# A change to a kernel

A Trainium2 kernel in Tile. Each change is traced through the code before it is run; then its result is given, and at the end why.

## The inputs

From the reference program:

~~~python
D_MODEL = 2048
BATCH = 1
SEQ = 512
DEPTH = 1
HEAD_DIM = 128
D_MIX = D_MODEL
FOX_HEADS = 8
NSA_HEADS = 8
NSA_KV_HEADS = 2
NSA_GROUP = NSA_HEADS // NSA_KV_HEADS
CMP_LEN = 32
CMP_STRIDE = 16
CMP_HIDDEN = 2 * HEAD_DIM
SLC_LEN = 64
SLC_TOPK = 16
WINDOW = 512
Q_BLOCK = 128
D_FF = ((8 * D_MODEL // 3 + 255) // 256) * 256
ROPE_THETA = 10000.0
NORM_EPS = 1e-6
MASK_VALUE = -1e30
SEL_BONUS = 1e6
D_IN = (3 * FOX_HEADS * HEAD_DIM + FOX_HEADS + NSA_HEADS * HEAD_DIM
        + 6 * NSA_KV_HEADS * HEAD_DIM + 3 * NSA_HEADS)
kernel_name = "hymba_fox_nsa_adaln_block"
_drawn_inputs = setup_inputs
def setup_inputs(seed: int = 0) -> dict:
    key = jax.random.key(seed)
    ks = jax.random.split(key, 24)
    f32 = jnp.float32
    nrm = lambda k, shape, s: jax.random.normal(k, shape, f32) * s
    L = DEPTH
    x = jax.random.normal(ks[0], (BATCH, SEQ, D_MODEL), f32)
    c = jax.random.normal(ks[1], (BATCH, D_MODEL), f32)
    offset = jax.random.randint(ks[2], (BATCH, 1), 0, 1024, dtype=jnp.int32)
    positions = offset + jnp.arange(SEQ, dtype=jnp.int32)[None, :]
    return {
        "x": x,
        "c": c,
        "positions": positions,
        "w_ada": nrm(ks[3], (L, D_MODEL, 6 * D_MODEL), 0.5 * D_MODEL ** -0.5),
        "b_ada": nrm(ks[4], (L, 6 * D_MODEL), 0.02),
        "norm_attn": 1.0 + nrm(ks[5], (L, D_MODEL), 0.02),
        "norm_ffn": 1.0 + nrm(ks[6], (L, D_MODEL), 0.02),
        "w_in": nrm(ks[7], (L, D_MODEL, D_IN), D_MODEL ** -0.5),
        "b_fgate": 2.0 + nrm(ks[8], (L, FOX_HEADS), 0.5),
        "cmp_pos": nrm(ks[9], (L, CMP_LEN, HEAD_DIM), 0.02),
        "w_kc1": nrm(ks[10], (L, CMP_LEN * HEAD_DIM, CMP_HIDDEN), (CMP_LEN * HEAD_DIM) ** -0.5),
        "w_kc2": nrm(ks[11], (L, CMP_HIDDEN, HEAD_DIM), CMP_HIDDEN ** -0.5),
        "w_vc1": nrm(ks[12], (L, CMP_LEN * HEAD_DIM, CMP_HIDDEN), (CMP_LEN * HEAD_DIM) ** -0.5),
        "w_vc2": nrm(ks[13], (L, CMP_HIDDEN, HEAD_DIM), CMP_HIDDEN ** -0.5),
        "beta_fox": 1.0 + nrm(ks[14], (L, FOX_HEADS * HEAD_DIM), 0.02),
        "beta_nsa": 1.0 + nrm(ks[15], (L, NSA_HEADS * HEAD_DIM), 0.02),
        "w_out": nrm(ks[16], (L, D_MIX, D_MODEL), D_MIX ** -0.5),
        "w_gate": nrm(ks[17], (L, D_MODEL, D_FF), D_MODEL ** -0.5),
        "w_up": nrm(ks[18], (L, D_MODEL, D_FF), D_MODEL ** -0.5),
        "w_down": nrm(ks[19], (L, D_FF, D_MODEL), D_FF ** -0.5),
        "final_norm": 1.0 + nrm(ks[20], (D_MODEL,), 0.02),
    }
def setup_inputs(seed=0):
    import zlib
    import numpy as np
    out = dict(_drawn_inputs(seed))
    spreads = {}
    factors = {'norm_attn': 8.0,
     'norm_ffn': 8.0,
     'cmp_pos': 8.0,
     'beta_fox': 8.0,
     'beta_nsa': 8.0,
     'final_norm': 2.878}
    for name, (base, spread) in spreads.items():
        noise = np.random.default_rng([zlib.crc32(name.encode()), seed]).standard_normal(out[name].shape)
        drawn = base * np.exp(spread * noise) if base else spread * noise
        out[name] = __import__('jax').numpy.asarray(drawn.astype(out[name].dtype))
    for name, factor in factors.items():
        out[name] = (out[name] * factor).astype(out[name].dtype)
    return out
~~~

## The kernel

This version passes the check below. Parts that the changes do not touch are left out, as marked.

~~~python
from contextlib import ExitStack
import numpy as np
import concourse.bass as bass
import concourse.tile as tile
from concourse import mybir
from concourse._compat import with_exitstack
F32 = mybir.dt.float32
F32R = mybir.dt.float32r
I32 = mybir.dt.int32
AF = mybir.ActivationFunctionType
OP = mybir.AluOpType
AX = mybir.AxisListType
P = 128
T = 512
NT = T // P
D = 2048
ND = D // P
DFF = 5632
HD = 128
FH = 8
# ... lines 21 to 27 left out
R_C, R_D, R_F, R_V = 1.0, 1.0, 1.0, 0.6
SCALE = HD ** -0.5
NCMP = 31
C_QF, C_KF, C_VF, C_FL = 0, 1024, 2048, 3072
# ... lines 32 to 58 left out
def _pi_parts():
    out, rest = [], TWO_PI
    for _ in range(3):
        e = 2.0 ** (np.floor(np.log2(rest)) - 7)
        v = np.floor(rest / e) * e
        out.append(float(v))
        rest -= v
    out.append(float(np.float32(rest)))
    return out
@with_exitstack
def hymba_block(ctx: ExitStack, tc: tile.TileContext, x, c, positions, w_ada, b_ada, norm_attn,
                norm_ffn, w_in, b_fgate, cmp_pos, w_kc1, w_kc2, w_vc1, w_vc2, beta_fox, beta_nsa,
                w_out, w_gate, w_up, w_down, final_norm, cst, out):
    nc = tc.nc
    x, out = x[0], out[0]
    w_ada, w_in, w_out = w_ada[0], w_in[0], w_out[0]
    w_gate, w_up, w_down = w_gate[0], w_up[0], w_down[0]
    w_kc1, w_kc2, w_vc1, w_vc2 = w_kc1[0], w_kc2[0], w_vc1[0], w_vc2[0]
    def pool(stack, name, bufs=1, **kw):
        return stack.enter_context(tc.tile_pool(name=name, bufs=bufs, **kw))
    con = pool(ctx, "con")
    aw = ExitStack()
    act = pool(aw, "act")
    wts = pool(aw, "wts")
    pk = ExitStack()
    ps = pool(pk, "ps", space=bass.MemoryType.PSUM)
    dram = pool(ctx, "dram", space=bass.MemoryType.DRAM)
    n_uid = [0]
    def uid(s):
        n_uid[0] += 1
        return f"{s}_{n_uid[0]}"
    SETS = {"mm": 4, "s": 3, "o": 1}
    BANKS_A = ["mm"] * 4
    BANKS_B = ["s", "s", "s", "o"]
    ctx.enter_context(tc.manual_schedule(engines={mybir.EngineType.SP}))
    def bank(tag, shape=(P, T)):
        return ps.tile(list(shape), F32, tag=tag, name=uid("ps" + tag), bufs=SETS[tag])
    def split_ap(t):
        return t.bitcast(F32)
# ... lines 98 to 101 left out
    md = ExitStack()
    mid = pool(md, "mid")
    st = ExitStack()
    early = pool(st, "early")
    st.enter_context(tc.manual_schedule())
    crow = early.tile([ND, P], F32, name="crow")
# ... lines 108 to 125 left out
    bfg = con.tile([P, FH], F32, name="bfg")
    nc.gpsimd.dma_start(bfg, b_fgate.to_broadcast([P, FH]))
    sl = con.tile([P, ND], F32, name="sl")
    se = con.tile([P, ND], F32, name="se")
    b = bank("o")
    nc.tensor.transpose(b[:, 0:ND], crow, ident[0:ND, 0:ND])
    crow = b[:, 0:ND]
    nc.scalar.activation(se, crow, AF.Exp, scale=-1.0)
# ... lines 134 to 148 left out
    def rows_of(r, tag, s):
        b = bank(tag)
        for t in range(NT):
            nc.tensor.matmul(b[:, t * P:(t + 1) * P], r[:, t:t + 1].to_broadcast([P, P]), ident,
                             start=True, stop=True)
        nc.scalar.copy(s, b)
        return s
    ssq = con.tile([P, NT], F32, name="ssq")
    ssq4 = early.tile([P, NT, 4], F32, name="ssq4")
    xT = early.tile([P, ND, T], F32, name="xT")
    tags = BANKS_A + BANKS_B
    for t in range(NT):
        for g in range(4):
            src = xtok[t, g // 2][:, g % 2, :]
            b = bank(tags[(t * 4 + g) % 8], (P, 4, P))
# ... lines 164 to 176 left out
    b = bank("s")
    nc.tensor.transpose(b[:, 0:P], rows1, ident)
    nc.vector.tensor_copy(vec[:, 0:P], b[:, 0:P])
    b = bank("s")
# ... lines 181 to 184 left out
    beta = vec[:, 128:144]
    fin = vec[:, 144:160]
    posT = vec[:, 160:192]
    rstd1 = rows_of(rstd_of(ssq, D, "rs1"), "mm", early.tile([P, T], F32, name="rstd1"))
    mod = con.tile([P, 96], F32, name="mod")
    spare, n_split = [], [0]
    def load_w(parts, ct, nk=2, extra=None, src=None, width=T, bufs=3):
        return fetch_w(parts, ct, nk, extra, src, width, bufs)()
    def fetch_w(parts, ct, nk=2, extra=None, src=None, width=T, bufs=3):
        pl = src or wts
        wr = pl.tile([P, nk, width], F32, tag="wr", name=uid("wr"), bufs=bufs)
        w = 0
        for part, n in parts:
            nc.sync.dma_start(wr[:, :, w:w + n], part(ct * nk * P, nk))
            w += n
        held = []
        def high():
# ... lines 202 to 206 left out
                wh = pl.tile([P, nk, width], F32R, tag="wh", name=uid("wh"), bufs=2)
                wl = pl.tile([P, nk, width], F32R, tag="wl", name=uid("wl"), bufs=2)
            todo = [(slice(0, w), wr[:, :, 0:w])]
            if extra is not None:
                e = extra[:, ct * nk:(ct + 1) * nk, :]
                todo.append((slice(w, w + e.shape[2]), e))
            held.extend((wh, wl, todo))
# ... lines 214 to 217 left out
        def low(sc, v):
            nc.vector.tensor_tensor(held[1][:, :, sc], v, split_ap(held[0])[:, :, sc], op=OP.subtract)
# ... lines 220 to 227 left out
        def high_now():
            early_high.append(1)
# ... lines 230 to 232 left out
    def cols(wd, c0, n):
        def f(r0, nk):
            return wd[r0:r0 + nk * P, c0:c0 + n].rearrange("(k p) n -> p k n", p=P)
        return (f, n)
    def cols2(wd, c0, step, cnt, n):
        return [cols(wd, c0 + i * step, n) for i in range(cnt)]
    def mm_ws(dst, wh, wl, k, w0, ah, al, first, last):
        w = slice(w0, w0 + P)
        nc.tensor.matmul(dst, wh[:, k, w], ah, start=first, stop=False)
        nc.tensor.matmul(dst, wh[:, k, w], al, start=False, stop=False)
        nc.tensor.matmul(dst, wl[:, k, w], ah, start=False, stop=last)
    def mm_as(dst, wh, wl, ah, al, first, last, **kw):
        nc.tensor.matmul(dst, ah, wh, start=first, stop=False, **kw)
        nc.tensor.matmul(dst, al, wh, start=False, stop=False, **kw)
        nc.tensor.matmul(dst, ah, wl, start=False, stop=last, **kw)
    def gemm(parts, a, nchunk, outs, extra=None, order=None, n_ada=0, n_cmp=0, n_att=0, k0=0, k1=None,
             hook=None, start=0, first=()):
        order = list(range(nchunk)) if order is None else order
        for ct in range(k0 // 2, (nchunk if k1 is None else k1) // 2):
            i = ct - k0 // 2
            wh, wl = first[i]() if i < len(first) else load_w(parts, order[2 * ct] // 2, extra=extra)
            pump(side_ada, n_ada)
            pump(side_cmp, n_cmp if ct > 1 else ct)
            pieces = [x for o in outs for x in bank_pieces(o)]
            for n, piece in enumerate(pieces):
                for k in range(2):
                    i = ct * 2 + k
                    piece(wh, wl, k, a[order[i]], i == start, i == nchunk - 1)
                if 2 * n + 2 in (len(pieces) - len(pieces) % 2, 2 * len(pieces)):
                    att.run(n_att)
            if hook is not None:
                hook(ct)
    def ahead(parts, ct=0, extra=None):
        w = load_w(parts, ct, extra=extra)
        return [lambda: w]
    def bank_pieces(out):
        kind, w0, n, b = out
        def ws(wh, wl, k, ahl, first, last):
            mm_ws(b, wh, wl, k, w0, *ahl, first, last)
        def tok(t):
            ts = slice(t * P, (t + 1) * P)
            def f(wh, wl, k, ahl, first, last):
                ah, al = ahl[0][:, ts], ahl[1][:, ts]
                if kind == "as":
                    mm_as(b[t][:, 0:n], wh[:, k, w0:w0 + n], wl[:, k, w0:w0 + n], ah, al, first, last)
                else:
                    pick = [v[:, k, 0:3 * P].rearrange("p (a b) -> p a b", b=P)[:, 0::2, :]
                            if kind == "as02" else v[:, k, w0:w0 + n] for v in (wh, wl)]
                    mm_as(b[t // 2][:, t % 2, :], pick[0], pick[1], ah, al,
                          first and t % 2 == 0, last, skip_group_check=True)
            return f
        return [ws] if kind == "ws" else [tok(t) for t in range(NT)]
    class Attention:
        def __init__(self):
            self.queue, self.wait, self.pv, self.credit = [], [], None, 0.0
        def step(self):
            if self.pv is not None:
# ... lines 290 to 295 left out
            if self.queue:
                it = self.queue.pop(0)
                it[0]()
                self.wait.append(it)
# ... lines 300 to 311 left out
    side_ada, side_cmp = [], []
    def pump(side, n):
        while n and side:
            try:
                next(side[0])
                n -= 1
            except StopIteration:
                side.pop(0)
    def ada_block(pl, sec, j, width=512, nj=2):
        acc = pl.tile([P, width], F32, tag="acc", name=uid("acc"), bufs=1)
        c0 = sec * D + j * width
        src = w_ada[:, c0:c0 + width].rearrange("(q p) n -> p q n", p=P)
        n = width // P
        for q0 in range(0, ND, nj):
            wr = wts.tile([P, nj, width], F32, tag="wr", name=uid("ad"), bufs=3)
            nc.sync.dma_start(wr, src[:, q0:q0 + nj, :])
            for q in range(nj):
                s = sl[:, q0 + q:q0 + q + 1]
                if q0 + q == 0:
                    nc.vector.tensor_scalar(acc, wr[:, q, :], s, None, op0=OP.mult)
                else:
                    nc.vector.scalar_tensor_tensor(acc, wr[:, q, :], s, acc, op0=OP.mult, op1=OP.add)
            yield
        b = bank("s")
        for i in range(n):
            nc.tensor.matmul(b[:, i:i + 1], acc[:, i * P:(i + 1) * P], one_col, start=True, stop=True,
                             skip_group_check=True)
        m0 = sec * ND + j * n
        nc.vector.tensor_tensor(mod[:, m0:m0 + n], b[:, 0:n], b_mod[:, m0:m0 + n], op=OP.add)
    a_vec = con.tile([P, 2, ND], F32, name="a_vec")
    def scale_vec(which, i0, n):
        s0 = (1 if which == 0 else 4) * ND + i0
        nv = n_attn if which == 0 else n_ffn
        nc.vector.scalar_tensor_tensor(a_vec[:, which, i0:i0 + n], mod[:, s0:s0 + n], 1.0,
                                       nv[:, i0:i0 + n], op0=OP.add, op1=OP.mult)
    def act_tile(name, i):
        h = act.tile([P, T], F32R, tag="ah", name=uid(name + "h"), bufs=ND)
        l = act.tile([P, T], F32R, tag="al", name=uid(name + "l"), bufs=ND)
        return h, l
    def modulate(which, i, src, rb, pl):
        return modulate_b(*modulate_a(which, i, src, rb, pl))
    def modulate_a(which, i, src, rb, pl):
        sh = mod[:, (0 if which == 0 else 3) * ND + i:(0 if which == 0 else 3) * ND + i + 1]
        t = pl.tile([P, T], F32, tag="mt", name=uid("mt"), bufs=2)
        nc.vector.scalar_tensor_tensor(t, src, a_vec[:, which, i:i + 1], rb, op0=OP.mult, op1=OP.mult)
        h, l = act_tile("u", i)
        nc.scalar.activation(h, t, AF.Identity, bias=sh)
        return h, l, t, sh
    def modulate_b(h, l, t, sh):
        nc.vector.scalar_tensor_tensor(l, t, sh, split_ap(h), op0=OP.add, op1=OP.subtract)
        return h, l
    cosT = sinT = None
    def tables():
# ... lines 365 to 371 left out
        for dst, turn in ((sinT, 0.0), (cosT, 0.25)):
# ... lines 373 to 377 left out
            nc.vector.tensor_scalar(kk, kk, MAGIC, None, op0=OP.subtract)
# ... lines 379 to 391 left out
    S0 = [bank(t) for t in BANKS_B]
    S1 = [bank("mm") for _ in range(3)]
    p_qn = [cols(w_in, C_QN, 512)]
    p_cmp = [cols(w_in, C_KC, 512)]
    p_s1 = [cols(w_in, C_KS, 256), cols(w_in, C_KW, 128)]
    part = None
    u = []
    NJ = ND // 2
    HJ = NJ // 2
# ... lines 401 to 406 left out
    def unit(w, k, i, n, m, outs):
        return lambda: bank_pieces(("ws", m * P, P, outs[m]))[0](w[0], w[1], k, u[i], i == 0, i == n - 1)
    def units(w, pr, outs, n):
        return [unit(w, k, 2 * pr + k, n, m, outs) for k in range(2) for m in range(len(outs))]
    def keep_half():
# ... lines 412 to 418 left out
        S0[:] = [bank(t) for t in BANKS_B]
    xsp = dram.tile([ND, P, T], F32, name="xsp")
# ... lines 421 to 428 left out
    tiles, accs, rows, sums, halves, fetched, todo = {}, {}, {}, {}, {}, {}, []
# ... lines 430 to 432 left out
    while step < SLOTS + 8 or todo:
        j, r = divmod(step, 8)
        if j < NJ:
            tiles[step] = early.tile([P, 2, T], F32, tag="adw", name=uid("ad"), bufs=ADW)
            for i, sec in ((0, 1), (1, 0)):
                c0 = sec * D + j * 256
                nc.sync.dma_start(tiles[step][:, :, i * 256:(i + 1) * 256],
                                  w_ada[:, c0:c0 + 256].rearrange("(q p) n -> p q n", p=P)[:, 2 * r:2 * r + 2, :])
# ... lines 441 to 444 left out
        i = AT.get(r, 3) if j < NJ else AT_END.get(r, 3)
        if 1 < j <= NJ and i < len(fetched[j - 1]):
            w = fetched[j - 1][i]()
            halves.setdefault(j - 1, []).append(w)
            pr = 2 * (j - 1 - HJ) + i // 2
            if j > HJ and i != 1:
                todo += units(w, pr, S0, ND)
# ... lines 452 to 464 left out
        if 0 <= n < SLOTS and on_pe(n):
            jj, q = n // 8, 2 * (n % 8) + 1
            first = n == 0 or not on_pe(n - 1)
            if first:
                rows[jj] = bank("mm")
            nc.tensor.matmul(rows[jj], sl[:, q:q + 1].to_broadcast([P, P]), tiles[n][:, 1, :],
                             start=first, stop=not on_pe(n + 1))
# ... lines 472 to 476 left out
        if n is not None:
            jj = n // 8
            sums[jj] = bank("mm")
            for av, one in ((rows.pop(jj), one_col[0:1, :]), (accs.pop(jj), one_col)):
                for i in range(4):
                    nc.tensor.matmul(sums[jj][:, i:i + 1], av[:, i * P:(i + 1) * P], one,
                                     start=one is not one_col and i == 0, stop=one is one_col,
                                     skip_group_check=True)
        n = due(step, 1)
        if n is not None:
            jj = n // 8
            for k2, sec in ((0, 1), (1, 0)):
                m0 = sec * ND + 2 * jj
# ... lines 490 to 496 left out
        if n is not None:
            u.extend([modulate_b(*h) for h in pend])
            jj = n // 8
            if jj == 0:
                halves[0].append(fetched[0][1]())
            if jj < HJ:
                todo += units(halves[jj][0], jj, S0, ND // 2) + units(halves[jj][1], jj, S1, ND)
            if jj == HJ - 1:
                todo.append(keep_half)
        n = due(step, 3 if step < SLOTS else 2)
        if n is not None and n // 8 >= HJ:
            todo += units(halves[n // 8][1], n // 8, S1, ND)
        for _ in range(3 if step >= 8 * HJ + LAGS[3] else 1 + (len(todo) > KEEP)):
# ... lines 510 to 514 left out
        if step == SLOTS + 6:
            z_first = [fetch_w(p_qn, HJ + i) for i in range(3)]
            w = z_first[0]()
            z_first[0] = lambda w=w: w
    for i in range(ND):
        nc.sync.dma_start(xsp[i], xT[:, i, :])
    st.close()
    at = ExitStack()
    pa = pool(at, "pa")
    pb = pool(at, "pb")
    ca = pa.tile([P, K_ALL - K_CM], F32, name="ca")
    cmask, cneg = ca[:, 0:P], ca[:, P:]
    def sc_tile(name):
        return pa.tile([P, T], F32, tag="sc", name=uid(name), bufs=5)
    def pair(tag, bufs, name, shape=(P, T)):
        return (pa.tile(list(shape), F32R, tag=tag + "h", name=uid(name + "h"), bufs=bufs),
                pa.tile(list(shape), F32R, tag=tag + "l", name=uid(name + "l"), bufs=bufs))
    def roped(src, dst, scale, ct, snt, n):
        sw = sc_tile("sw")[:, 0:n]
        r = sc_tile("r")[:, 0:n]
        nc.scalar.activation(sw[0:64], src[64:128], AF.Copy, scale=scale)
        nc.scalar.activation(sw[64:128], src[0:64], AF.Copy, scale=scale)
        nc.vector.scalar_tensor_tensor(r, src, scale, ct, op0=OP.mult, op1=OP.mult)
# ... lines 538 to 541 left out
        nc.vector.tensor_tensor(l, r, split_ap(h), op=OP.subtract)
    def evac_pair(src, dst, scale=None):
        h, l = dst
        if scale is None:
            nc.scalar.copy(h, src)
            nc.vector.tensor_tensor(l, src, split_ap(h), op=OP.subtract)
        else:
            nc.scalar.activation(h, src, AF.Copy, scale=scale)
            nc.vector.scalar_tensor_tensor(l, src, scale, split_ap(h), op0=OP.mult, op1=OP.subtract)
# ... lines 551 to 558 left out
    def v_banks():
        return [bank("mm", (P, 2, 256)) for _ in range(2)]
# ... lines 561 to 565 left out
    def q_tmp(name):
        return pa.tile([P, T], F32, tag="qh", name=uid(name), bufs=6)
    kch = pa.tile([P, 2, 32], F32R, name="kch")
    kcl = pa.tile([P, 2, 32], F32R, name="kcl")
    vch = pa.tile([P, 2, P], F32R, name="vch")
    vcl = pa.tile([P, 2, P], F32R, name="vcl")
    def compress(which, w1, w2d):
        hb = bank("s", (P, 256))
        for s in range(2):
# ... lines 575 to 580 left out
            for g in range(2):
                raw = q_tmp("cr").rearrange("p (l b) -> p l b", b=32)
# ... lines 583 to 587 left out
            for l0 in range(16 * s, 16 * s + 16, 2):
                wr = sc_tile("w1")
                nc.sync.dma_start(wr.rearrange("p (l n) -> p l n", n=256),
                                  w1[l0 * P:(l0 + 2) * P, :].rearrange("(l p) n -> p l n", p=P))
                w = pair("k", 6, "w1")
# ... lines 593 to 601 left out
        ht = pa.tile([P, 2, 2, 32], F32, name=f"ht{which}")
        nc.vector.memset(ht, 0.0)
        g1 = q_tmp("g1")[0:63, 0:256]
        g2 = q_tmp("g2")[0:63, 0:256]
        nc.scalar.copy(g1, hb[0:63])
        nc.vector.tensor_tensor(g2, g1, g1, op=OP.mult)
        nc.vector.tensor_scalar(g2, g2, 0.044715 * GC, GC, op0=OP.mult, op1=OP.add)
        nc.vector.tensor_tensor(g2, g2, g1, op=OP.mult)
        nc.scalar.activation(g2, g2, AF.Tanh)
        nc.vector.tensor_scalar(g2, g2, 1.0, 0.5, op0=OP.add, op1=OP.mult)
        nc.vector.tensor_tensor(g2, g1, g2, op=OP.mult)
        yield
        b = bank("s", (P, 2, 64))
# ... lines 615 to 618 left out
        if which == 0:
            b = bank("s", (P, 2, 32))
            for m in range(2):
                nc.tensor.matmul(b, w2[:, m, :], ht[:, m], start=m == 0, stop=m == 1)
            sw = q_tmp("kcsw")[:, 0:64].rearrange("p (g b) -> p g b", b=32)
            kr = pa.tile([P, 2, 32], F32, name="kcr")
# ... lines 625 to 632 left out
            nc.vector.tensor_tensor(kcl, kr, split_ap(kch), op=OP.subtract)
        else:
            for g in range(2):
                b = bank("s", (P, P))
                for m in range(2):
                    hr = pa.tile([P, 4, 32], F32, tag="hr", name=uid("hr"), bufs=1)
# ... lines 639 to 642 left out
        yield
    def z_qn(g, nxt, **kw):
        Z = [bank("mm") for _ in range(4)]
        gemm([cols(w_in, C_QN + 512 * g, 512)], u, ND, [("ws", i * P, P, Z[i]) for i in range(4)], **kw)
        w = nxt()
        if g == 0:
            for i in range(4):
                nc.vector.tensor_tensor(part[:, i, :], part[:, i, :], Z[i], op=OP.add)
        for i in range(4):
            qn[4 * g + i] = pair("q", 6, "qn")
            roped(part[:, i, :] if g == 0 else Z[i], qn[4 * g + i], SCALE, cosT, sinT, T)
        return w
    wsm = pa.tile([P, T], F32, tag="osum", name="wsm").rearrange("p (k n) -> p k n", n=32)
# ... lines 656 to 662 stand in the diff
    bks = [bank("mm", (P, 288)) for _ in range(NT)]
    gemm(p_v0, u, ND, [("as", 0, 288, bks)], extra=wsm, n_cmp=7, first=w_v0)
    p_v1 = cols2(w_in, C_VS + P, 256, 3, P)
    w_v1 = ahead(p_v1)
    tri = sc_tile("tri")
    nc.sync.dma_start(tri, cst[:, K_TRI:K_TRI + T])
    zsm = pa.tile([P, NT, 32], F32, name="zsm")
    vn = {0: v_tiles()}
    for t in range(NT):
        nc.scalar.copy(zsm[:, t, :], bks[t][:, 256:288])
        evac_pair(bks[t][:, 0:256], (vn[0][0][:, t, :], vn[0][1][:, t, :]))
    lf = pa.tile([P, NT, 8], F32, name="lf")
    la = pa.tile([P, NT, 8], F32, name="la")
    lb = pa.tile([P, NT, 8], F32, name="lb")
    nc.vector.tensor_tensor(lf, zsm[:, :, 0:8], bfg[:, None, :].to_broadcast([P, NT, 8]), op=OP.add)
    nc.scalar.activation(la, lf, AF.Abs)
    nc.scalar.activation(la, la, AF.Exp, scale=-1.0)
    nc.scalar.activation(la, la, AF.Ln, bias=1.0)
    nc.vector.tensor_scalar(lb, lf, 0.0, None, op0=OP.min)
    nc.vector.tensor_tensor(lf, lb, la, op=OP.subtract)
    gate = pa.tile([P, NT, 24], F32, name="gate")
    nc.scalar.activation(gate, zsm[:, :, 8:32], AF.Exp, scale=-1.0)
    nc.vector.tensor_scalar(gate, gate, 1.0, None, op0=OP.add)
    nc.vector.reciprocal(gate, gate)
    b = bank("s")
    for t in range(NT):
        nc.tensor.matmul(b[0:8, t * P:], lf[:, t, :], tri[:, 0:T - t * P],
                         start=t == 0, stop=t == NT - 1)
    cumd = dram.tile([8, 4, T], F32, name="cumd")
    cum = [pa.tile([8, T], F32R, tag="sc", name=f"cum{i}", bufs=5) for i in range(4)]
    nc.scalar.copy(cum[0], b[0:8, :])
    nc.vector.tensor_tensor(cum[1], b[0:8, :], split_ap(cum[0]), op=OP.subtract)
    for i in range(2):
        nc.vector.tensor_scalar(cum[2 + i], split_ap(cum[i]), -1.0, None, op0=OP.mult)
    for i in range(4):
        nc.gpsimd.dma_start(cumd[:, i, :], split_ap(cum[i]))
# ... lines 699 to 705 stand in the diff
        box = {}
        def score(t):
            def f():
                n = (t + 1) * P
                qs = slice(t * P, n)
                s = bank("s")[:, 0:n]
                nc.tensor.matmul(s, qp[0][:, qs], kp[0][:, 0:n], start=True, stop=False)
                nc.tensor.matmul(s, qp[0][:, qs], kp[1][:, 0:n], start=False, stop=False)
                nc.tensor.matmul(s, qp[1][:, qs], kp[0][:, 0:n], start=False, stop=bias is None)
                if bias is not None:
                    L, R, r0 = bias
                    nc.tensor.matmul(s, L[r0:r0 + 4, qs], R[r0:r0 + 4, 0:n], start=False, stop=True)
                nc.vector.tensor_tensor(s[:, qs], s[:, qs], cs[:, K_NEG:K_NEG + P], op=OP.add)
                mx = pa.tile([P, 1], F32, tag="mx", name=uid("mx"), bufs=4)
                ls = pa.tile([P, 1], F32, tag="ls", name=uid("ls"), bufs=4)
# ... lines 721 to 724 left out
                if gcol is not None:
# ... lines 726 to 729 left out
        def flip(t):
            def f():
# ... lines 732 to 734 left out
                tb = bank("s", (P, NT, P))
# ... lines 736 to 739 left out
        def pv():
            if first:
                obank["o"] = bank("o")
                if pre is not None:
                    pre(obank["o"])
            n = 3 * NT
            for i, (vi, pi, k) in enumerate([(vi, 0, k) for k in range(NT) for vi in range(2)]
                                            + [(0, 1, k) for k in range(NT)]):
                nc.tensor.matmul(obank["o"][:, k * P:], vp[vi][:, k, v0:v0 + P],
                                 box["hl"[pi]][:, 4 * k:3 * k + NT, :], start=first and pre is None and i == 0,
                                 stop=pv_done is not None and i == n - 1)
            if pv_done is not None:
                pv_done(obank["o"])
        return [(score(t), flip(t), pv if t == NT - 1 else None) for t in range(NT)]
    def head_out(grp, h):
        def f(ob):
# ... lines 756 to 758 left out
            if h == 0:
                osum[grp] = [pa.tile([P, T], F32, tag="osum", name=f"osum{grp}")]
                nc.scalar.activation(osum[grp][0], ob, AF.Square)
# ... lines 762 to 764 left out
            if grp == 0 and h == FH - 1:
                osum[grp].append(sq)
            else:
                nc.gpsimd.tensor_tensor(osum[grp][0], osum[grp][0], sq, op=OP.add)
        return f
    def sum_rstd(tiles, n, tag, name, b=None):
        b = bank(tag) if b is None else b
        for i, a in enumerate(tiles):
            for t in range(NT):
                nc.tensor.matmul(b[:, t:t + 1], a[:, t * P:(t + 1) * P], one_col, start=i == 0 and t == 0,
                                 stop=i == len(tiles) - 1, skip_group_check=True)
        return rstd_of(b[:, 0:NT], n, name)
    def nsa_items(g):
        box = {}
        def score(t):
            def f():
                qs = slice(t * P, (t + 1) * P)
                sb = bank("s", (P, 4, 32))
# ... lines 783 to 791 left out
                m4 = pa.tile([P, 4], F32, tag="m4", name=uid("m4"), bufs=2)
                nc.vector.tensor_reduce(m4, p, axis=AX.X, op=OP.max)
                nc.vector.tensor_tensor(p, p, m4.unsqueeze(2).to_broadcast([P, 4, 32]), op=OP.subtract)
# ... lines 795 to 803 left out
        def flip(t):
            def f():
# ... lines 806 to 808 left out
                tb = bank("s", (P, P))
# ... lines 810 to 829 left out
    bkk = bank("mm")
    gemm(p_v1, u, ND, [("ws", P, P, bkk), ("as02", 0, 2 * P, bks)], n_ada=1, n_att=R_C, first=w_v1)
    w_q1 = ahead([cols(w_in, C_QN + 512, 512)])
# ... lines 833 to 835 left out
    p_qk = [[cols(w_in, c + 256 * pr, 256) for c in (C_QF, C_KF)] for pr in range(4)]
    w_qk = z_qn(1, lambda: ahead(p_qk[0]), n_ada=1, n_att=R_D, first=w_q1)
# ... lines 838 to 841 left out
    def mix_chunk(src, i, rb):
        (nc.gpsimd if i >= FH or i % 2 else nc.vector).tensor_tensor(src, src, rb, op=OP.mult)
        h, l = act_tile("y", i)
        nc.scalar.activation(h, src, AF.Copy, scale=beta[:, i:i + 1])
        nc.vector.scalar_tensor_tensor(l, src, beta[:, i:i + 1], split_ap(h), op0=OP.mult, op1=OP.subtract)
        y[i] = (h, l)
    def reload(i):
        o = sc_tile("or")
        nc.sync.dma_start(o, osp[i])
        return o
    def mix_nsa():
        while "r" not in rs_n:
            yield
        rb = rows_of(rs_n["r"], "s", q_tmp("rbn"))
        yield
        for h in range(NH):
            mix_chunk(reload(8 + h), 8 + h, rb)
            yield
# ... lines 860 to 866 stand in the diff
        p_vf = [cols(w_in, C_VF + 256 * pr, 256)]
        w_vf = ahead(p_vf)
        qk = []
        for i in range(2):
            q = pair("q", 6, "qf")
            evac_pair(Z[i], q, SCALE)
            k = pair("k", 6, "kf")
            evac_pair(Z[2 + i], k)
            qk.append((q, k))
        bks = v_banks()
        gemm(p_vf, u, ND, [("as2", 0, 256, bks)], n_ada=1, n_att=R_V,
             hook=mix_hook if pr == 3 else None, first=w_vf)
        if pr < 3:
            w_qk = ahead(p_qk[pr + 1])
        vf = v_evac(bks)
        if pr % 2 == 0:
            L = mid.tile([P, T], F32R, tag="cos", name=uid("L"))
            R = mid.tile([P, T], F32R, tag="sin", name=uid("R"))
            nc.vector.memset(split_ap(L), 1.0)
            nc.vector.memset(split_ap(R), 1.0)
            for i in range(4):
                h = 2 * pr + i
                nc.gpsimd.dma_start(split_ap(L)[32 * i:32 * i + 2, :], cumd[h, 0:2, :])
                nc.gpsimd.dma_start(split_ap(R)[32 * i + 2:32 * i + 4, :], cumd[h, 2:4, :])
        if pr == 0:
            att.queue.append((lambda: None,
                              lambda: rs_n.update(r=sum_rstd(osum[1], NH * HD, "s", "rsn")), None))
        for i in range(2):
            h = 2 * pr + i
            att.queue += branch_items(qk[i][0], qk[i][1], vf, i * P, None, (L, R, 32 * (h % 4)),
# ... lines 897 to 918 stand in the diff
    fs = ExitStack()
    ring1 = pool(fs, "ring1", side="right", reuse_waits="tile")
    rs = ExitStack()
    res = pool(rs, "res", side="right", reuse_waits="tile")
    wo = ExitStack()
    pf = sqp = pool(wo, "pf")
    hT = [res.tile([P, T], F32, name=f"hT{i}") for i in range(ND)]
    hsd = [dram.tile([P, T], F32, name=f"hsd{i}") for i in range(ND)]
    def add_sq(src, i, acc, name):
        if i == 0:
            acc["t"] = sqp.tile([P, T], F32, tag="osum", name=name)
            nc.scalar.activation(acc["t"], src, AF.Square)
            return
# ... lines 932 to 935 left out
        else:
            sum_tok(acc, sq, False, i == ND - 1)
    def sum_tok(acc, a, first, last):
        for t in range(NT):
            nc.tensor.matmul(acc["b"][:, t:t + 1], a[:, t * P:(t + 1) * P], one_col, start=first and t == 0,
                             stop=last, skip_group_check=True)
    def res_add(i0, Z, sec, acc, name):
        for m in range(len(Z)):
            i = i0 + m
            nc.vector.scalar_tensor_tensor(hT[i], Z[m], mod[:, sec * ND + i:sec * ND + i + 1], hT[i],
                                           op0=OP.mult, op1=OP.add)
            if acc is not None:
                add_sq(hT[i], i, acc, name)
    KG, NG, HT = ND // 2, DFF // 256, T // 2
# ... lines 950 to 954 left out
    def w_load(s):
        g, k = divmod(s, KG)
        c = slice(g * HT, (g + 1) * HT)
        raw[s] = ring1.tile([P, 4, HT], F32, tag="raw", name=uid("raw"), bufs=6)
        nc.sync.dma_start(raw[s][:, 0:2, :], wu_v[:, :, k, c])
        nc.sync.dma_start(raw[s][:, 2:4, :], wg_v[:, :, k, c])
    def w_sums(s):
        f, t = raw[s], ring1.tile([P, 4, HT], F32, tag="sum", name=uid("sum"), bufs=2)
        nc.vector.tensor_tensor(t[:, 0:2, :], f[:, 1:3, :], f[:, 0:1, :].to_broadcast([P, 2, HT]), op=OP.add)
        nc.vector.tensor_tensor(t[:, 2, :], t[:, 0, :], f[:, 2, :], op=OP.add)
        nc.vector.tensor_tensor(t[:, 3, :], t[:, 2, :], f[:, 3, :], op=OP.add)
        sums[s] = t
    def x_high(s):
        hx[s] = ring1.tile([P, 3, HT], F32R, tag="hx", name=uid("hx"), bufs=3)
        nc.scalar.copy(hx[s], raw[s][:, 1:4, :])
    def x_low(s):
        lx[s] = ring1.tile([P, 3, HT], F32R, tag="lx", name=uid("lx"), bufs=4)
        nc.scalar.activation(lx[s], raw[s][:, 1:4, :], AF.Copy, scale=-1.0)
        nc.gpsimd.dma_start(split_ap(lx[s]), raw[s][:, 1:4, :], accum_op=OP.add)
# ... lines 974 to 976 left out
    def s_split(s):
# ... lines 978 to 980 left out
        nc.vector.tensor_tensor(ls[s], sums[s], split_ap(hs[s]), op=OP.subtract)
    V, tmix, ur = {}, {}, {}
    def u_raw(k):
        ur[k] = []
        for i in (k, k + KG):
            dst = hT[i] if k < 5 else ev.tile([P, T], F32, tag="ev", name=uid("ur"), bufs=6)
            nc.vector.scalar_tensor_tensor(dst, hT[i], a_vec[:, 1, i:i + 1], rb, op0=OP.mult, op1=OP.mult)
            ur[k].append(dst.rearrange("p (a b) -> p a b", b=HT))
    def u_mix(k, eng):
        a, b = ur[k]
        t = ring2.tile([P, 4, HT], F32, tag="tmix", name=uid("tmix"), bufs=2)
        eng.tensor_tensor(t[:, 0, :], a[:, 1, :], a[:, 0, :], op=OP.subtract)
        eng.tensor_tensor(t[:, 3, :], b[:, 1, :], t[:, 0, :], op=OP.subtract)
        eng.tensor_tensor(t[:, 2, :], b[:, 1, :], a[:, 1, :], op=OP.subtract)
        eng.tensor_tensor(t[:, 1, :], t[:, 3, :], b[:, 0, :], op=OP.subtract)
        tmix[k] = t
    def u_split(k):
# ... lines 998 to 1001 left out
        sa, sb = (mod[:, 3 * ND + i:3 * ND + i + 1] for i in (k, k + KG))
        for lo, n, v, sh in ((0, 1, a[:, 0:1, :], sa), (1, 2, b, sb), (3, 2, t[:, 0:2, :], None),
                            (5, 1, t[:, 2:3, :], dsh[:, k:k + 1]), (6, 1, t[:, 3:4, :], sb)):
            d = slice(lo, lo + n)
            if sh is None:
                nc.scalar.copy(h[:, d, :], v)
                nc.vector.tensor_tensor(l[:, d, :], v, split_ap(h)[:, d, :], op=OP.subtract)
            else:
                nc.scalar.activation(h[:, d, :], v, AF.Identity, bias=sh)
                nc.vector.scalar_tensor_tensor(l[:, d, :], v, sh, split_ap(h)[:, d, :], op0=OP.add, op1=OP.subtract)
# ... lines 1012 to 1034 left out
    def evac(g):
        g2, g1, u1, u2 = (ev_tile() for _ in range(4))
        tt = nc.vector.tensor_tensor
        nc.scalar.copy(g2, B["P1"])
        tt(g1, g2, B["P2"], op=OP.add)
        tt(g2, g2, B["P6"], op=OP.subtract)
        tt(u1, g2, B["P7"], op=OP.add)
        tt(g2, g2, B["P5"], op=OP.subtract)
        tt(u2, B["P5"], u1, op=OP.subtract)
        tt(g2, g2, B["P3"], op=OP.add)
        tt(u1, u1, B["P4"], op=OP.add)
        return g, g1, g2, u1, u2
    def glu(g, g1, g2, u1, u2):
        nc.scalar.activation(g1, g1, AF.Silu)
        nc.scalar.activation(g2, g2, AF.Silu)
        nc.vector.scalar_tensor_tensor(u1, u1, -1.0, g1, op0=OP.mult, op1=OP.mult)
        nc.vector.tensor_tensor(u2, u2, g2, op=OP.mult)
# ... lines 1052 to 1086 stand in the diff
    nc.vector.tensor_tensor(dsh, mod[:, 3 * ND + KG:4 * ND], mod[:, 3 * ND:3 * ND + KG], op=OP.subtract)
    r2 = rstd_of(hsum["b"][:, 0:NT], D, "rs2")
# ... lines 1089 to 1096 stand in the diff
    ev = pool(es, "ev", reuse_waits="tile")
    ring2 = pool(us, "ring2", reuse_waits="tile")
    upool = [pool(us, "u0", reuse_waits="tile")]
    ada5, acc5 = {}, {}
    def ada_load(n):
        j, q = divmod(n, 4)
        ada5[n] = ring2.tile([P, 4, HT], F32, tag="tmix", name=uid("ad"), bufs=2)
        c = slice(5 * D + j * HT, 5 * D + (j + 1) * HT)
        nc.sync.dma_start(ada5[n], w_ada[q * T:(q + 1) * T, c].rearrange("(q p) n -> p q n", p=P))
    def ada_add(n, i):
        j, q = n // 4, 4 * (n % 4) + i
        w, s1 = ada5[n][:, i, :], sl[:, q:q + 1]
        if q == 0:
            acc5[j] = ring2.tile([P, HT], F32, tag="acc", name=uid("acc"), bufs=2)
# ... lines 1111 to 1113 left out
    def ada_sum(j):
# ... lines 1115 to 1119 left out
        m0 = 5 * ND + 2 * j
        nc.vector.tensor_tensor(mod[:, m0:m0 + 2], b[:, 0:2], b_mod[:, m0:m0 + 2], op=OP.add)
    rb = ps2.tile([P, T], F32, tag="y", name=uid("py"), bufs=8)
    for t in range(NT):
        nc.tensor.matmul(rb[:, t * P:(t + 1) * P], r2[:, t:t + 1].to_broadcast([P, P]), ident, start=True, stop=True)
    w_sums(3)
# ... lines 1126 to 1133 left out
    for s in range(S):
        g, k = divmod(s, KG)
        if s + 6 < S:
            w_load(s + 6)
        if s + 3 < KG:
            u_raw(s + 3)
            if s + 3 == KG - 1:
                rs.close()
                upool.append(pool(us1, "u1", side="right", reuse_waits="tile"))
# ... lines 1143 to 1148 left out
        if 4 <= s + 3 < S:
            x_low(s + 3)
        if 3 <= s + 2 < S:
            x_high(s + 2)
            if s + 2 > 3:
                w_sums(s + 2)
# ... lines 1155 to 1162 left out
        if k == KG - 1 and s < S - 1:
# ... lines 1164 to 1167 left out
            late.append(lambda e=e: glu(*e))
# ... lines 1169 to 1171 left out
    ft = ExitStack()
    hT = []
# ... lines 1174 to 1176 left out
    hT += [hp.tile([P, T], F32, name=f"hU{i}") for i in range(5)]
    wts = region("wts2")
    pf = region("pf2")
    f_pool = {("h", 0): region("fh0")}
    sqp = region("hp1")
    hT += [sqp.tile([P, T], F32, name=f"hU{i}") for i in range(5, ND)]
# ... lines 1183 to 1190 left out
    def banks4():
        which[0] ^= 1
        return [bank(t) for t in (BANKS_B if which[0] else BANKS_A)]
    def h_tile(i):
        r = pf.tile([P, T], F32, tag="hr", name=uid("hr"), bufs=8)
# ... lines 1196 to 1202 left out
        nc.vector.tensor_tensor(l, r, split_ap(h), op=OP.subtract)
        return h, l
    w_first = [fetch_w([cols(w_down, 0, 512)], 0)]
# ... lines 1206 to 1211 left out
    ms.close()
    kk.close()
    pk = ExitStack()
    ps = pool(pk, "ps3", space=bass.MemoryType.PSUM, reuse_waits="tile")
    a += [h_tile(i) for i in range(6, 12)]
    for p, ph in enumerate(phases):
# ... lines 1218 to 1220 left out
        for g in range(4):
            Z = banks4()
            def hook(ct):
                if p == 0 and ct == 2:
                    for i in range(4 * g, 4 * g + 4):
                        nc.sync.dma_start(hT[i], hsd[i])
                if p == 3 and g == 3 and ct == 2:
                    fsum["b"] = bank("o")
                    sum_tok(fsum, fsum["t"], True, False)
                if nxt and (ct % 2 or nk < 12):
                    b.append(h_tile(nxt.pop(0)))
            gemm([cols(w_down[P * ph[0]:], 512 * g, 512)], a, nk, [("ws", m * P, P, Z[m]) for m in range(4)],
                 hook=hook, first=w_first if p == 0 and g == 0 else ())
            res_add(4 * g, Z, 5, fsum if p == 3 else None, "fsum")
        a = b
    rf = rstd_of(fsum["b"][:, 0:NT], D, "rs3")
    for i in range(ND):
        nc.scalar.activation(hT[i], hT[i], AF.Copy, scale=fin[:, i:i + 1])
    for t in range(NT):
        for g in range(4):
            b = bank(tags[(t * 4 + g) % 8])
            for i in range(4):
                nc.tensor.transpose(b[:, i * P:(i + 1) * P], hT[4 * g + i][:, t * P:(t + 1) * P], ident)
            ot = pf.tile([P, T], F32, tag="hr", name=uid("ot"), bufs=8)
            if g % 2:
                nc.vector.tensor_scalar(ot, b, rf[:, t:t + 1], None, op0=OP.mult)
            else:
                nc.scalar.activation(ot, b, AF.Copy, scale=rf[:, t:t + 1])
# ... lines 1249 to 1252 left out
_INS = ["x", "c", "positions", "w_ada", "b_ada", "norm_attn", "norm_ffn", "w_in", "b_fgate", "cmp_pos",
        "w_kc1", "w_kc2", "w_vc1", "w_vc2", "beta_fox", "beta_nsa", "w_out", "w_gate", "w_up", "w_down",
        "final_norm"]
def kernel(**inputs):
# ... lines 1257 to 1260 left out
    for name in _INS + ["cst"]:
        a = _constants() if name == "cst" else np.ascontiguousarray(inputs[name])
        arrays[f"in_{name}_dram"] = a
        args.append(nc.dram_tensor(f"in_{name}_dram", a.shape, mybir.dt.from_np(a.dtype),
                                   kind="ExternalInput").ap())
    args.append(nc.dram_tensor("out_0_dram", (1, T, D), F32, kind="ExternalOutput").ap())
# ... lines 1267 to 1270 left out
~~~

## The check

Each version is built for the chip and then run in the instruction-level simulator with its race detector on. The run must end, and the outputs must be finite and agree with the reference within bounds. A version can fail by a data race, a semaphore race, a deadlock, NaN or inf, wrong values, a read of memory that it has not written, or a refusal by the build. The simulator fills memory that was never written with NaN and refuses most reads of bytes that still belong to an earlier tile. Tile gives a tile its slot at its first write; tiles of one tag take their slots in the order in which the code first writes them, while other ready work may be reordered; a deadlock over slots is found when the kernel is built.

## Change 1, to the kernel above

~~~diff
--- before.py
+++ after.py
@@ -656,7 +656,7 @@
     nc.sync.dma_start(wsm[:, :, 0:8], w_in[:, C_FL:C_FL + 8].rearrange("(k p) n -> p k n", p=P))
     nc.sync.dma_start(wsm[:, :, 8:32], w_in[:, C_GN:C_GN + 24].rearrange("(k p) n -> p k n", p=P))
     p_v0 = cols2(w_in, C_VS, 512, 2, P)
-    w_v0 = z_qn(0, lambda: ahead(p_v0, extra=wsm), k0=ND // 2, start=ND // 2, first=z_first)
+    w_v0 = z_qn(0, lambda: ahead(p_v0, extra=wsm) + ahead(p_v0, 1, extra=wsm), k0=ND // 2, start=ND // 2, first=z_first)
     nc.sync.dma_start(ca, cst[:, K_CM:])
     side_cmp.append(compress(0, w_kc1, w_kc2))
     side_cmp.append(compress(1, w_vc1, w_vc2))
@@ -699,7 +699,7 @@
     pump(side_cmp, 1000)
     spare.append(mid)
     todo_ada = [(sec, j) for sec in (2, 3, 4) for j in range(4)]
-    side_ada.extend(ada_block(pa, sec, j) for sec, j in todo_ada[:9])
+    side_ada.extend(ada_block(pa, sec, j) for sec, j in todo_ada[:10])
     osp = dram.tile([FH + NH, P, T], F32, name="osp")
     osum = {}
     def branch_items(qp, kp, vp, v0, gcol, bias, pv_done, obank, first, pre=None):
@@ -860,7 +860,7 @@
     side_mix = [mix_nsa()]
     def mix_hook(ct):
         if ct >= 1:
-            pump(side_mix, 1 if ct == 1 else 2)
+            pump(side_mix, 1)
     for pr in range(4):
         Z = [bank("mm") for _ in range(4)]
         gemm(p_qk[pr], u, ND, [("ws", i * P, P, Z[i]) for i in range(4)], n_ada=1, n_att=R_F, first=w_qk)
@@ -897,22 +897,54 @@
                                       head_out(0, h), {}, True)
     while "r" not in rs_n:
         att.step()
-    pump(side_mix, 1000)
     def out_group(i0, n, tags):
         Z = [bank(t) for t in tags[:n]]
-        return [cols(w_out, i0 * P, n * P)], y, ND, [("ws", m * P, P, Z[m]) for m in range(n)]
+        return p_out[i0], y, ND, [("ws", m * P, P, Z[m]) for m in range(n)]
     order = list(range(8, 16)) + list(range(8))
-    g0 = out_group(0, 4, BANKS_A)
-    gemm(*g0, order=order, n_ada=1, n_att=1.25, k1=8)
+    groups = [(0, 4, BANKS_A), (4, 2, BANKS_B), (6, 4, BANKS_A), (10, 4, BANKS_B), (14, 2, BANKS_A)]
+    p_out = {i0: [cols(w_out, i0 * P, n * P)] for i0, n, _ in groups}
+    def load_out(i0, ct):
+        return load_w(p_out[i0], order[2 * ct] // 2)
+    def products(g, ct, w):
+        gemm(*g, order=order, k0=2 * ct, k1=2 * ct + 2, first=[lambda: w])
+    g0 = out_group(*groups[0])
+    gemm(*g0, order=order, n_ada=1, n_att=1.25, k1=8, hook=lambda ct: pump(side_mix, 2 if ct == 0 else 1000))
+    w1 = [load_out(4, ct) for ct in range(2)]
     att.drain()
-    rb = rows_of(sum_rstd(osum[0], FH * HD, "o", "rsf"), "o", q_tmp("rbf"))
-    fox = order[8:]
-    def fox_hook(ct):
-        for h in fox[2 * ct:2 * ct + 2]:
-            mix_chunk(reload(h), h, rb)
-    g1 = out_group(4, 2, BANKS_B)
-    gemm(*g1, order=order, n_ada=1, k1=8, hook=fox_hook)
     pump(side_ada, 1000)
+    ms = ExitStack()
+    ms.enter_context(tc.manual_schedule())
+    fox = {h: reload(h) for h in range(4)}
+    r = sum_rstd(osum[0], FH * HD, "o", "rsf")
+    g1 = out_group(*groups[1])
+    products(g1, 0, w1[0])
+    rb = rows_of(r, "o", q_tmp("rbf"))
+    w1.append(load_out(4, 2))
+    products(g1, 1, w1[1])
+    def fox_pair(h):
+        for i in (h, h + 1):
+            nc.vector.tensor_tensor(fox[i], fox[i], rb, op=OP.mult)
+        for i in (h, h + 1):
+            y[i] = act_tile("y", i)
+            nc.scalar.activation(y[i][0], fox[i], AF.Copy, scale=beta[:, i:i + 1])
+        for i in (h, h + 1):
+            nc.vector.scalar_tensor_tensor(y[i][1], fox[i], beta[:, i:i + 1], split_ap(y[i][0]),
+                                           op0=OP.mult, op1=OP.subtract)
+        if h + 5 < FH:
+            for i in (h + 4, h + 5):
+                fox[i] = reload(i)
+    fox_pair(0)
+    w1.append(load_out(4, 3))
+    products(g1, 2, w1[2])
+    fox_pair(2)
+    w0 = [load_out(0, 4)]
+    products(g1, 3, w1[3])
+    fox_pair(4)
+    w0.append(load_out(0, 5))
+    products(g0, 4, w0[0])
+    fox_pair(6)
+    w0.append(load_out(0, 6))
+    products(g0, 5, w0[1])
     spare.clear()
     at.close()
     md.close()
@@ -1052,35 +1084,47 @@
         nc.gpsimd.dma_start(hd[g][:, :, 0:HT], u1)
         nc.gpsimd.dma_start(hd[g][:, :, HT:], u2)
     hsum = {"n": 14}
-    side_ada.extend(ada_block(pf, sec, j) for sec, j in todo_ada[9:])
-    for i0, n, g in ((0, 4, g0), (4, 2, g1), (6, 4, BANKS_A), (10, 4, BANKS_B), (14, 2, BANKS_A)):
-        k0 = 8 if i0 < 6 else 0
-        if i0 >= 6:
-            g = out_group(i0, n, g)
-        def x_hook(ct):
-            if ct == k0 // 2 + 2:
+    side_ada.extend(ada_block(pf, sec, j) for sec, j in todo_ada[10:])
+    w, owed = w0[2], None
+    starts = [6, 4, 0, 0, 0]
+    n_ada = {4: range(4, 8), 6: range(8), 10: range(4), 14: (2,)}
+    for n_grp, (i0, n, tags_) in enumerate(groups):
+        g = (g0, g1)[n_grp] if n_grp < 2 else out_group(i0, n, tags_)
+        c0 = starts[n_grp]
+        for ct in range(c0, 8):
+            if ct < 7:
+                nw = load_out(i0, ct + 1)
+            elif n_grp < 4:
+                nw = load_out(groups[n_grp + 1][0], starts[n_grp + 1])
+            pump(side_ada, ct in n_ada.get(i0, ()))
+            products(g, ct, w)
+            w = nw
+            if ct == c0 and owed is not None:
+                owed()
+            if ct == (7 if i0 == 0 else c0 + 2):
                 for i in range(i0, i0 + n):
                     nc.sync.dma_start(hT[i], xsp[i])
-            if i0 == 10 and 2 <= ct < 8:
-                w_load(ct - 2)
+            if i0 == 10 and ct >= 3:
+                w_load(ct - 3)
             if i0 == 14:
-                if ct == 2:
-                    hsum["b"] = bank("s")
-                    sum_tok(hsum, hsum["t"], True, False)
-                if 1 <= ct < 3:
-                    w_sums(ct - 1)
-                if 1 <= ct < 4:
-                    x_high(ct - 1)
-                if 1 <= ct < 5:
-                    x_low(ct - 1)
+                if ct == 0:
+                    w_load(5)
+                if ct in (1, 2, 5):
+                    w_sums({1: 0, 2: 1, 5: 2}[ct])
+                if ct in (1, 3, 5):
+                    x_high(ct // 2)
+                if ct in (2, 4, 6, 7):
+                    x_low((2, 4, 6, 7).index(ct))
                 if 3 <= ct < 5:
                     s_split(ct - 3)
                 if ct == 5:
-                    w_sums(2)
-        gemm(*g, order=order, k0=k0, hook=x_hook, n_ada=1)
-        res_add(i0, [o[3] for o in g[3]], 2, hsum, "hsum")
-        for i in range(i0, i0 + n):
-            nc.gpsimd.dma_start(hsd[i], hT[i])
+                    hsum["b"] = bank("s")
+                    sum_tok(hsum, hsum["t"], True, False)
+        def owed(i0=i0, n=n, g=g):
+            res_add(i0, [o[3] for o in g[3]], 2, hsum, "hsum")
+            for i in range(i0, i0 + n):
+                nc.gpsimd.dma_start(hsd[i], hT[i])
+    owed()
     pump(side_ada, 1000)
     scale_vec(1, 0, ND)
     dsh = con.tile([P, KG], F32, name="dsh")
@@ -1089,8 +1133,6 @@
     pk.close()
     wo.close()
     aw.close()
-    ms = ExitStack()
-    ms.enter_context(tc.manual_schedule())
     kk = ExitStack()
     ps2 = pool(kk, "ps2", space=bass.MemoryType.PSUM, reuse_waits="tile")
     es, us, us1 = ExitStack(), ExitStack(), ExitStack()
~~~

### Trace

1. Hunks in order.
 - `w_v0` becomes two prefetched chunks: tags `wr` (3), `wh`/`wl` (2 each).
 - `side_ada` takes `todo_ada[:10]`, leaving two blocks for later.
 - `mix_hook` pumps one step per call.
 - The code around `att.drain()` is rewritten: `p_out`, `load_out`, `products`, a manual schedule from there on, and fox tiles in tag `sc` (5). PSUM is four `mm` for g0, two `s` for g1, and `o` for the sums and then `rb`. Chunks g0 4 and 5 run before `at.close()`, and chunk 6 is prefetched before it.
 - The group loop loads one chunk ahead, defers `res_add` through `owed`, and re-times the `ring1` work.
 - The later entry of `ms` is removed.

2. `w_v0`. In `gemm`, `first[i]()` is taken for i = 0 and 1, and ct = 2 calls `load_w(parts, order[4] // 2)`, chunk 2. No chunk is doubled or skipped. The two `ahead` calls come after the gemm of `z_qn` has been written, so the `wh` slots they need are freed by matmuls already in the program. `wsm` is filled by two earlier sync DMAs. This closes.

3. Mix count. Is every `y[8..15]` present before its matmul? `mix_hook` fires for ct 1..7, seven pumps. If `r` is known, one makes `rb` and six make y[8]..y[13]. g0 ct 0 reads y[8], y[9]; its hook then pumps 2, giving y[14], y[15]; ct 3 reads those. Is `r` known early enough? Each ct calls `att.run` twice, so a q/k gemm gives about 16 steps and a v gemm about 9.6. Counting 36 items for each NSA group (the enqueuing lines are omitted), about 40 wait at pr = 0. They finish in pr = 1, followed by the `rs_n.update` item, well before pr = 3. Three pumps after that point would suffice, and seven are there.

4. Slots of y. `ah`/`al` have ND = 16. y[8] takes the slot of u[0] and is made at hook ct 2, after the last read of u[0] at ct 0. y[9] follows at ct 3. y[0..7] take u[8..15], all read before. This closes.

5. Fox tiles. `fox = {h: reload(h) for h in range(4)}` takes 4 of 5 `sc` slots. `fox_pair(0)` writes all reads of fox[0] and fox[1] first, then `reload(4)` (fifth slot) and `reload(5)` (slot of fox[0]). `fox_pair(2)` reloads 6 and 7; `fox_pair(4)` tests 9 < 8 and reloads nothing. SP waits only on work written earlier. In-place `tensor_tensor` precedes the ACT copy, and both are tracked accesses. Operands are SBUF, legal for both engines.

6. PSUM before the close. The sum takes `o`, `rstd_of` reads it, and `rows_of(r, "o", ...)` takes `o` again after that read. g1 holds two `s`, g0 four `mm`. `att.drain()` and `pump(side_ada, 1000)` come before g1's first write, so they have all of `s`. No cycle.

7. Accumulation coverage. g0: chunks 0..3 by `gemm(..., k1=8)`, 4 and 5 by `products`, 6 and 7 in the loop with `starts[0]` = 6. g1: 0..3, then 4..7 with `starts[1]` = 4. In `products`, `i == start` is true only for chunk 0 and `i == nchunk - 1` only for chunk 7. Start and stop therefore fall once per group. Indices: products(g0, 4) reads y[0], y[1], made by `fox_pair(0)`; products(g0, 5) reads y[2], y[3]. Correct.

8. Weight slots under the manual schedule. `w1[0]`, `w1[1]` hold both `wh` slots if both come from `wts`. `load_out(4, 2)` follows products(g1, 0), `load_out(4, 3)` follows products(g1, 1), and the three `w0` loads each follow the next products. In the loop `nw` is loaded with only `w` unread. At ct = 7 the next group's first chunk is loaded: (4, 4), (6, 0), (10, 0), (14, 0). For the last group `nw` stays stale, but nothing reads it. Two slots suffice.

9. Can an ada block ask for `s` while g3 holds all three? `todo_ada[10:]` is two blocks of 8 yields. Pumps: 4 in g1 (ct 4..7), 8 in g2, 4 in g3 (ct 0..3), 16 in all. Pump 9, at g2 ct 4, ends block one and takes `s`; g1's `res_add` was written after products(g2, 0), so `s` is free. Pump 16 at g3 ct 3 is the eighth yield of block two, so the bank is not yet taken. The pump at g4 ct 2 takes it, after `owed()` for g3 at g4 ct 0. `hsum["b"]` takes `s` at g4 ct 5. The constants fit exactly.

10. `owed`. Default arguments bind `i0, n, g`. It is called before the next `def owed`, at ct == c0, and once more after the loop. g2 reuses `mm` after g0's `res_add`, written in g1; g4 uses `mm` after g2's, written in g3. hT[0..3] is loaded at g0 ct 7, hT[4], hT[5] at g1 ct 6, the rest at ct 2, each before its `res_add`. Blocks 0..3 of `todo_ada` made section 2 of `mod` before.

11. `ring1`. `w_load` 0..4 at g3 ct 3..7 and 5 at g4 ct 0: six tiles for six `raw` slots. `w_sums` 0, 1 at ct 1, 2; `s_split` 0, 1 at ct 3, 4; `w_sums(2)` at ct 5, so two `sum` slots suffice. `x_high` 0, 1, 2 at ct 1, 3, 5 (three slots), `x_low` 0..3 at ct 2, 4, 6, 7 (four slots). Each reads a raw tile loaded earlier. The later `w_sums(3)` has a free slot.

12. The load carried over the close. `w0.append(load_out(0, 6))` stands before `spare.clear()` and `md.close()`, and its tiles are read by products(g0, 6, w) after `ring1`, `res` and `pf` are opened. Can `wh`/`wl` lie in `mid`? `spare.append(mid)` and `spare, n_split = [], [0]` suggest that `high` sometimes takes its pair from there, since `wh = pl.tile` is indented as one branch. The choosing lines are left out, so where chunk 6 lands cannot be fixed. If it lay in `mid`, its bytes would be read after the pool had ended. The branch that is printed takes it from `wts`, which lives until `aw.close()`, and there the carry is sound.

13. Moving `ms` up puts pool closes and opens inside a manual schedule. `st.close()` closed `early` along with one. `pf` waits only for accesses already written, apart from the case of step 12.

14. Weighing. Coverage, bank counts and ring depths all close with exact constants. The riskiest new access is the read of chunk 6's `wh`/`wl` after `md.close()`; the printed line `wh = pl.tile(...)` with `pl = src or wts` closes it for the printed branch, and the hidden branch remains a doubt. The forecast is that the version passes.

Verdict before the run: it passes the check (chance of passing: 66 in 100).

### Result

The version passed the check. It also gave the right result on a Trainium2 chip.

## Why change 1 passed

A near version deadlocked:

~~~text
DeadlockException: Deadlock detected!
Tile pss_1670_9150 (needed by I-9151, InstMatmult from kernel.py::337) is waiting for a slot of tag 's' of pool 'ps' (bufs=3); all of that tag's slots are held by pss_1642_8977, pss_1643_8978, pss_1644_8979.
Tile wh_1673_9185 (needed by I-9187, InstTensorCopy from kernel.py::215) is waiting for a slot of tag 'wh' of pool 'wts' (bufs=2); all of that tag's slots are held by wh_1663_9109, wh_1668_9146.
Tile wr_1686_9284 (needed by I-9285, InstDMACopy from kernel.py::198) is waiting for a slot of tag 'wr' of pool 'wts' (bufs=3); all of that tag's slots are held by wr_1672_9183, wr_1676_9216, wr_1680_9249.
[cut]
~~~

From that version to this one:

~~~diff
--- before.py
+++ after.py
@@ -252,5 +252,5 @@
             i = ct - k0 // 2
             wh, wl = first[i]() if i < len(first) else load_w(parts, order[2 * ct] // 2, extra=extra)
-            pump(side_ada, n_ada(ct) if callable(n_ada) else n_ada)
+            pump(side_ada, n_ada)
             pump(side_cmp, n_cmp if ct > 1 else ct)
             pieces = [x for o in outs for x in bank_pieces(o)]
@@ -864,6 +864,5 @@
     for pr in range(4):
         Z = [bank("mm") for _ in range(4)]
-        gemm(p_qk[pr], u, ND, [("ws", i * P, P, Z[i]) for i in range(4)],
-             n_ada=lambda ct: 1 + (pr > 1 and ct % 2), n_att=R_F, first=w_qk)
+        gemm(p_qk[pr], u, ND, [("ws", i * P, P, Z[i]) for i in range(4)], n_ada=1, n_att=R_F, first=w_qk)
         p_vf = [cols(w_in, C_VF + 256 * pr, 256)]
         w_vf = ahead(p_vf)
@@ -1089,5 +1088,5 @@
     w, owed = w0[2], None
     starts = [6, 4, 0, 0, 0]
-    n_ada = {4: range(4, 8), 6: range(8), 10: range(5), 14: (2,)}
+    n_ada = {4: range(4, 8), 6: range(8), 10: range(4), 14: (2,)}
     for n_grp, (i0, n, tags_) in enumerate(groups):
         g = (g0, g1)[n_grp] if n_grp < 2 else out_group(i0, n, tags_)
~~~

The easiest place to break is the last ada block's bank. Under the manual schedule, group `(10, 4, BANKS_B)` takes three `s` banks and `o`, and its `res_add` is written only in the next group. `ada_block` asks for `s` after its 8 yields. `side_ada.extend(... todo_ada[10:])` adds two blocks. `pump` carries on into the next block after a `StopIteration`, so pump 9 ends block one and gives block two its first yield. Pump 16 gives its eighth, and pump 17 takes `s`. The passing counts are 4, 8 and 4, so pump 17 is the one in group 14 at ct 2, after `owed()` at ct 0 has written the reads that free the banks.

The near version has `10: range(5)`. Pump 17 then comes at ct 4 of group 10. The message fits: `pss_1670_9150` waits for `s`, held by `pss_1642_8977`, `pss_1643_8978` and `pss_1644_8979`, likely the three banks of that group. Their release needs products and a `res_add` written after the waiting matmul. The `wh` and `wr` waits are likely downstream.

The `callable(n_ada)` lines cannot move this count, because `pump(side_ada, 1000)` empties the first ten blocks beforehand. The rule, that a tile waits for its tag's slot in written order, comes from the stated slot rule, the code and the message.

The trace in hindsight. Step 9 decided it: "Pump 16 at g3 ct 3 is the eighth yield of block two", 4 + 8 + 4 = 16, and pump 17 falls at group 14's ct 2. The near run confirms that boundary: one pump more in group 10 deadlocks. Step 12's doubt about where chunk 6 lands rested on the left-out choosing lines; the pass shows that its read is sound in this version. Step 3's 36 items and step 6's `rstd_of` also rested on left-out lines, and the result agrees with both.

To carry over. When a generator that takes a PSUM bank at its end is pumped between product groups under a manual schedule, count its yields to the pump that takes the bank, and check that the group open there leaves a bank of that tag free.
